# A change to a kernel

A Trainium2 kernel in Tile. Each change is traced through the code before it is run; then its result is given, and at the end why.

## The inputs

From the reference program:

~~~python
D_MODEL = 1024
BATCH = 1
SEQ = 256
DEPTH = 2
N_MIXERS = 2
N_RET_LAYERS = (DEPTH + 1) // 2
N_MLA_LAYERS = DEPTH // 2
ROPE_BASE = 10000.0
NORM_EPS = 1e-6
RET_HEADS = 4
RET_QK_DIM = D_MODEL // RET_HEADS
RET_V_DIM = 2 * RET_QK_DIM
RET_WIDTH = RET_HEADS * RET_V_DIM
RET_CHUNK = 128
MLA_HEADS = 16
MLA_NOPE = 128
MLA_ROPE = 64
MLA_V = 128
Q_LORA = 3 * D_MODEL // 4
KV_LORA = D_MODEL // 4
MLA_WIDTH = MLA_HEADS * MLA_V
Q_BLOCK = 128
PLE_DIM = 256
DEPTH_2 = 1
CONV_CH = D_MODEL // 2
CONV_K = 31
CONV_GROUPS = 8
POOL_CH = D_MODEL // 2
POOL_WINDOWS = (2, 4, 8, 16)
N_POOL_GROUPS = len(POOL_WINDOWS)
POOL_GROUP_CH = POOL_CH // N_POOL_GROUPS
POOL_GROUP_OUT = D_MODEL // N_POOL_GROUPS
N_BRANCH = 2
COL_A_VAL = CONV_CH
COL_A_GATE = 2 * CONV_CH
COL_POOL = 2 * CONV_CH + POOL_CH
COL_GATE_A = COL_POOL + D_MODEL
IN_COLS = COL_POOL + N_BRANCH * D_MODEL
D_FF = ((8 * D_MODEL // 3 + 127) // 128) * 128
FFN_K = 3
ALPHA = (2.0 * DEPTH_2) ** 0.25
LN_EPS = 1e-5
def setup_inputs(seed=0):
    out = dict(first_inputs(seed))
    for name, value in second_inputs(seed + 1).items():
        if name != "x":
            out[name + "_2"] = value
    return out
def setup_inputs(seed=0):
    import zlib
    import numpy as np
    out = dict(_drawn_inputs(seed))
    spreads = {}
    factors = {'post_norm_g': 2.781,
     'ret_gn_g': 3.234,
     'mla_q_norm_g': 5.723,
     'mla_kv_norm_g': 3.746,
     'b_ada_2': 8.0,
     'w_dw_a_2': 3.903,
     'b_dw_a_2': 8.0,
     'ln_a_g_2': 35.102,
     'ln_a_b_2': 64.0,
     'w_pw_a_2': 3.651,
     'pool_scale_2': 64.0,
     'ln1_b_2': 2.856,
     'b_dw_f_2': 27.409,
     'ln2_b_2': 2.832}
    for name, (base, spread) in spreads.items():
        noise = np.random.default_rng([zlib.crc32(name.encode()), seed]).standard_normal(out[name].shape)
        drawn = base * np.exp(spread * noise) if base else spread * noise
        out[name] = __import__('jax').numpy.asarray(drawn.astype(out[name].dtype))
    for name, factor in factors.items():
        out[name] = (out[name] * factor).astype(out[name].dtype)
    return out
~~~

## The kernel

This version passes the check below. Parts that the changes do not touch are left out, as marked.

~~~python
import math
from contextlib import ExitStack
import numpy as np
import concourse.bass as bass
import concourse.tile as tile
from concourse import mybir
from concourse._compat import with_exitstack
from concourse.masks import make_identity
F32 = mybir.dt.float32
F32R = mybir.dt.float32r
I32 = mybir.dt.int32
AF = mybir.ActivationFunctionType
ALU = mybir.AluOpType
ADD, SUB, MUL = ALU.add, ALU.subtract, ALU.mult
AX = mybir.AxisListType
P = 128
S = 256
D = 1024
DB = D // P
RMS_EPS = 1e-6
LN_EPS = 1e-5
ALPHA = 2.0 ** 0.25
NEG = -3.0e38
D_FF = 2816
FB = D_FF // P
NG = 258
VECS = [
# ... lines 28 to 32 left out
VOFF = {}
# ... lines 34 to 37 left out
NV = _o
CSTS = [("dmask", 4 * 384), ("causal", 256), ("rec", 64)]
COFF = {}
# ... lines 41 to 44 left out
NC = _o
def frequencies():
    f = np.empty((P, 2), np.float32)
    for c, half in ((0, 128), (1, 32)):
        e = np.arange(half, dtype=np.float32) / np.float32(half)
        f[:, c] = np.tile(10000.0 ** (-e.astype(np.float64)), P // half)
    return f
def constants():
# ... lines 53 to 64 left out
    cst[:, o + P:o + S] = np.where(k <= q, 0.0, NEG)
    o = COFF["rec"]
    for g, w in enumerate((2, 4, 8, 16)):
        cst[:, o + 16 * g:o + 16 * g + 16] = 1.0 / np.minimum(np.arange(16) + 1, w)
    return cst.astype(np.float32)
@with_exitstack
def tile_kernel(ctx, tc, order, xT, pT, pos, vec, cst, cv, rows, wada, wts, outT):
    nc = tc.nc
    V, A, T, G = nc.vector, nc.scalar, nc.tensor, nc.gpsimd
    cp = ctx.enter_context(tc.tile_pool(name="cp", bufs=1))
    hp_ = ctx.enter_context(tc.tile_pool(name="half", bufs=14))
    wp = ctx.enter_context(tc.tile_pool(name="wp", bufs=5))
    tp = ctx.enter_context(tc.tile_pool(name="tp", bufs=8))
    sp = ctx.enter_context(tc.tile_pool(name="sp", bufs=8))
    pp = ctx.enter_context(tc.tile_pool(name="pp", bufs=8, space=bass.MemoryType.PSUM))
    dp = ctx.enter_context(tc.tile_pool(name="dp", bufs=1, space=bass.MemoryType.DRAM))
    uid = [0]
    def nm(s):
        uid[0] += 1
        return f"{s}_{uid[0]}"
    def bank():
        return pp.tile([P, 512], F32, tag="bank", name=nm("ps"))
    def bank2():
        return bank().rearrange("p (b t) -> p b t", b=2)
    class Blk:
        def __init__(self, nb, dt=F32):
            self.t = [hp_.tile([P, 4, S], dt, tag="half", name=nm("half")) for _ in range((nb + 3) // 4)]
        def __getitem__(self, k):
            return self.t[k // 4][:, k % 4, :]
        def span(self, k, n):
            return self.t[k // 4][:, k % 4:k % 4 + n, :]
        def pair(self, i):
            return self.span(2 * i, 2)
    class Wide(Blk):
        def __init__(self, extra):
            self.t = [hp_.tile([P, 4, S + extra], F32, tag="half", name=nm("half")) for _ in range(2)]
    def two(nb):
        return Blk(nb, F32R), Blk(nb, F32R)
    def vtiles():
        return (hp_.tile([P, 2, 512], F32R, tag="half", name=nm("half")),
                hp_.tile([P, 512], F32, tag="half", name=nm("half")))
    def t2(dt=F32):
        return tp.tile([P, 2, S], dt, tag="t2", name=nm("t2"), bufs=6)
    def t1(dt=F32, tag="t1", bufs=8):
        return tp.tile([P, S], dt, tag=tag, name=nm("t1"), bufs=bufs)
    def small(n):
        return sp.tile([P, n], F32, tag="small", name=nm("sm"), bufs=8)
    class Seq:
        def __init__(self, entries, width=P, parts=True, ready=(), by=None):
            self.e, self.w, self.i, self.parts, self.ready, self.by = entries, width, 0, parts, list(ready), by
        def next(self):
            per = D // self.w
            s = self.i % per
            if s == 0:
                self.h, self.l = load(self.e[self.i:self.i + per], self.w, self.parts, self.ready.pop(0) if self.ready else None, self.by)
            self.i += 1
            sl = slice(s * self.w, (s + 1) * self.w)
            return self.h[:, sl], self.l[:, sl]
    def fetch(entries, width, parts=True, step=D, pinned=False):
        g = len(order)
        order.append((width, list(entries)))
        n = len(entries) * width
        tag, bufs = (("raw", 6), ("wh", 5), ("wl", 5))[0 if parts else [0, 1][g % len([0, 1])]]
        raw = wp.tile([P, D], F32, tag=tag, name=nm("raw"), bufs=bufs)
        for o in range(0, n, step):
            e = min(n, o + step)
            d = nc.sync.dma_start(out=raw[:, o:e], in_=wts[g, :, o:e])
            if pinned:
                tc.keep_in_program_order(d)
        return raw[:, :n]
    def load(entries, width, parts=True, raw=None, by=None):
        if raw is None:
            raw = fetch(entries, width, parts)
        if not parts:
            return raw, raw
        n = raw.shape[1]
        hi = wp.tile([P, D], F32R, tag="wh", name=nm("wh"), bufs=5)[:, :n]
        lo = wp.tile([P, D], F32R, tag="wl", name=nm("wl"), bufs=5)[:, :n]
# ... lines 143 to 145 left out
        else:
            A.copy(hi, raw)
        second.tensor_sub(lo, raw, hi.bitcast(F32))
        return hi, lo
    def nouter(name, ms, kbs, c0=0):
        return [(name, kb * P, c0 + m * P) for m in ms for kb in kbs]
    def split(hi, lo, src, scale=None):
        if scale is None:
            A.copy(hi, src)
            V.tensor_sub(lo, src, hi.bitcast(F32))
        else:
            A.activation(hi, src, AF.Copy, scale=scale)
            V.scalar_tensor_tensor(lo, src, scale, hi.bitcast(F32), MUL, SUB)
    clk = [0.0]
    queue = []
    busy = [False]
    def after(us, fn):
        queue.append((clk[0] + us, fn))
        queue.sort(key=lambda e: e[0])
    mods = {"rate": None, "last": 0.0, "n": 0}
    def mod_rate(us):
        mods["rate"], mods["last"] = us, clk[0]
    def tick(us):
        clk[0] += us
        if busy[0]:
            return
        busy[0] = True
        if mods["rate"] and clk[0] - mods["last"] >= mods["rate"] and mods["n"] < 41:
            mods["last"] = clk[0]
            ada()
        while queue and queue[0][0] <= clk[0]:
            queue.pop(0)[1]()
        busy[0] = False
    def drain():
        busy[0] = True
        while queue:
            due, fn = queue.pop(0)
            clk[0] = max(clk[0], due)
            fn()
        busy[0] = False
    def cols(r):
        return math.prod(r.shape[1:])
    def mm(ps, l, r, first, last):
        T.matmul(ps, l[0], r[0], start=first, stop=False)
        T.matmul(ps, l[0], r[1], start=False, stop=False)
        T.matmul(ps, l[1], r[0], start=False, stop=last)
        tick(3 * cols(r[0]) / 2400.0)
    def mm32(ps, w, r, first, last):
        T.matmul(ps, w, r, start=first, stop=last)
        tick(4 * r.shape[-1] / 2400.0)
    def rhs(pair, kb):
        return pair[0][kb], pair[1][kb]
    xt = Blk(DB)
    vc = cp.tile([P, NV], F32, name="vec")
    posi = tp.tile([P, S], I32, tag="t1", name="posi", bufs=8)
    cs = cp.tile([P, NC], F32, name="cst")
    def load_x(q):
        tc.keep_in_program_order(nc.sync.dma_start(out=xt.pair(q), in_=xT[:, 2 * q:2 * q + 2, :]))
    v0 = [("ret_in", kb * P, 2048) for kb in range(8)]
    tc.keep_in_program_order(nc.sync.dma_start(out=vc, in_=vec))
    load_x(0)
    v0raw = []
    for q in range(3):
        v0raw.append(fetch(v0[2 * q:2 * q + 2], 512, q >= 1, 512 if q == 0 else D, True))
        if q < 2:
            load_x(q + 1)
        if q == 1:
            load_x(3)
    tc.keep_in_program_order(nc.sync.dma_start(out=posi, in_=pos.partition_broadcast(P)))
    ident = cp.tile([P, P], F32, name="ident")
    make_identity(nc, ident)
    ones = cp.tile([P, P], F32, name="ones")
    V.memset(ones, 1.0)
    wu = bank()
    for _ in range(9):
        T.matmul(wu[:, :P], ones, ones, start=True, stop=True)
    eps_r = cp.tile([P, 1], F32, name="eps_r")
    V.memset(eps_r, RMS_EPS)
    eps_l = cp.tile([P, 1], F32, name="eps_l")
    V.memset(eps_l, LN_EPS)
    eps_a = cp.tile([P, 1], F32, name="eps_a")
    V.memset(eps_a, LN_EPS / ALPHA ** 2)
    A.copy(cp.tile([P, 1], F32, name="first"), eps_l)
    def col(name, i, n=1):
        o = VOFF[name] + i
        return vc[:, o:o + n]
    def cc(name, o, n):
        return cs[:, COFF[name] + o:COFF[name] + o + n]
    def sum_pairs(pairs, fold=False):
        tot = None
        for i, p in enumerate(pairs):
            sq = t2()
            A.activation(sq, p, AF.Square)
            if tot is None:
                tot = sq
            elif fold or i < len(pairs) - 1:
                V.tensor_add(tot, tot, sq)
        if fold:
            V.tensor_add(tot[:, 0, :], tot[:, 0, :], tot[:, 1, :])
            return [tot[:, 0:1, :]]
        return [tot, sq] if len(pairs) > 1 else [tot]
    def warm(x):
        A.activation(small(1), x, AF.Abs_reciprocal_sqrt, bias=eps_r)
    class Sums:
        def __init__(self, both, fold):
            self.both, self.fold, self.tot, self.own, self.ps = both, fold, None, False, None
        def feed(self, x):
            sq = t2()
            A.activation(sq, x, AF.Square)
            if self.tot is None:
                self.tot = [sq, x]
                return
            V.tensor_add(self.tot[0], self.tot[0], sq)
            if self.both:
                new = self.tot[1] if self.own else t2()
                V.tensor_add(new, self.tot[1], x)
                self.tot[1], self.own = new, True
        def put(self, pieces, first, last):
            for ps, p in zip(self.ps, pieces):
                n = p.shape[1]
                for b in range(n):
                    T.matmul(ps, ones, p[:, b, :], start=first and b == 0, stop=last and b == n - 1)
        def flush(self):
            if self.ps is not None:
                return
            self.ps = [bank()[:, :S] for _ in range(2 if self.both else 1)]
            warm(self.tot[0][:, 0, 0:1])
            for i, t in enumerate(self.tot if self.fold else []):
                if i == 0 or self.own:
                    V.tensor_add(t[:, 0, :], t[:, 0, :], t[:, 1, :])
                    self.tot[i] = t[:, 0:1, :]
            self.put(self.tot, True, False)
        def end(self, x, last):
            self.flush()
            sq = t2()[:, :x.shape[1], :]
            A.activation(sq, x, AF.Square)
            self.put([sq, x], False, last)
    def sum_mm(ps, pairs):
        bs = [p[:, b, :] for p in pairs for b in range(p.shape[1])]
        for k, x in enumerate(bs):
            T.matmul(ps, ones, x, start=(k == 0), stop=(k == len(bs) - 1))
    def newton(r0, ve, out, eps=None):
        t = t1()
        V.tensor_mul(t, r0, r0)
        u = t1()
        if eps is None:
            V.tensor_mul(u, ve, t)
        else:
            V.scalar_tensor_tensor(u, ve, eps, t, ADD, MUL)
        V.scalar_tensor_tensor(out, u, 3.0, r0, SUB, MUL)
        return out
    def rms_neg2(ps, n, out=None):
        ve = t1()
        V.tensor_scalar(ve, ps, 1.0 / n, RMS_EPS, MUL, ADD)
        r0 = t1()
        A.activation(r0, ps, AF.Abs_reciprocal_sqrt, bias=eps_r, scale=1.0 / n)
        return newton(r0, ve, t1(tag="nr", bufs=3) if out is None else out)
    def ln_stats(ps, n, eps=(eps_l, LN_EPS)):
        mu = t1(tag="mu", bufs=2)
        A.activation(mu, ps[0], AF.Copy, scale=1.0 / n)
        msq = t1()
        A.activation(msq, ps[0], AF.Square, scale=1.0 / n)
        var = t1()
        V.scalar_tensor_tensor(var, ps[1], 1.0 / n, msq, MUL, SUB)
        r0 = t1()
        A.activation(r0, var, AF.Abs_reciprocal_sqrt, bias=eps[0])
        return mu, newton(r0, var, t1(tag="nr", bufs=3), eps=eps[1])
    def bc2(t, n=2):
        return t.unsqueeze(1).to_broadcast([P, n, S])
    mod = cp.tile([P, 48], F32, name="mod")
    sc = cp.tile([P, D], F32, name="siluc")
    def ada_steps():
        def fetch(n):
            ch = sp.tile([P, D], F32, tag="ada1", name=nm("adach"), bufs=2)
            tc.keep_in_program_order(nc.sync.dma_start(out=ch, in_=wada[n * P:(n + 1) * P, :]))
            return ch
        have = [fetch(0), fetch(1)]
# ... lines 323 to 333 left out
    def every(us, n, step):
        def run():
            step()
            if n > 1:
                every(us, n - 1, step)
        after(us, run)
    def ada():
        mods["n"] += 1
        next(ada_it, None)
# ... lines 343 to 347 left out
    MAGIC = 1.5 * 2.0 ** 23
    def trig(fcol, cos_out, sin_out):
# ... lines 350 to 352 left out
        V.tensor_scalar(n, ang, 1.0 / two_pi, MAGIC, MUL, ADD)
        V.tensor_scalar(n, n, MAGIC, None, SUB)
        r = t1()
        V.scalar_tensor_tensor(r, n, -C1, ang, MUL, ADD)
# ... lines 357 to 362 left out
        q = t1()
        V.scalar_tensor_tensor(q, r, math.pi / 2, w, ADD, SUB)
        V.tensor_scalar(q, q, math.pi, -math.pi, ALU.min, ALU.max)
        A.activation(cos_out, q, AF.Sin)
    cosT = cp.tile([P, S], F32, name="cosT")
    sinT = cp.tile([P, S], F32, name="sinT")
    cos4 = cp.tile([P, S], F32, name="cos4")
    sin4 = cp.tile([P, S], F32, name="sin4")
    def prenorm(x, layer, then):
        pair = two(DB)
        for b in range(DB):
            split(pair[0][b], pair[1][b], x[b], col("pre_norm_g", layer * 8 + b))
        def squares():
            sq = sum_pairs([x.pair(b) for b in range(4)], layer == 1)
            after(3.9 if layer else 1.64, lambda: stats(sq))
        def stats(sq):
            ps = bank()[:, :S]
            sum_mm(ps, sq)
            then(rms_neg2(ps, D))
        after(3.33, squares)
        return pair
    rot = tp.tile([P, 2, S], F32, tag="rot", name="rot", bufs=2)
    cosR, sinR = rot[:, 0, :], rot[:, 1, :]
    rc = cp.tile([P, 2], F32, name="rc")
    cosT = t2()
    r0 = {}
    def have_r0(nr):
        r0["nr"] = nr
        for b in range(2):
            dg = t1()
            V.scalar_tensor_tensor(dg[:, :P], ident, -0.5, nr[:, b * P:(b + 1) * P], MUL, MUL, accum_out=rc[:, b:b + 1])
        V.scalar_tensor_tensor(cosR, cosT[:, 0, :], -0.5, nr, MUL, MUL)
        V.scalar_tensor_tensor(sinR, cosT[:, 1, :], -0.5, nr, MUL, MUL)
# ... lines 396 to 398 left out
    xp = prenorm(xt, 0, have_r0)
    after(3.72, lambda: trig(col("freq", 0), cosT[:, 0, :], cosT[:, 1, :]))
    after(21.4, lambda: tc.keep_in_program_order(nc.sync.dma_start(out=cs, in_=cst)))
    def trig4():
        trig(col("freq", 1), cos4, sin4)
        for q in (0, 2):
            V.tensor_scalar(sin4[32 * q:32 * q + 32, :], sin4[32 * q:32 * q + 32, :], -1.0, None, MUL)
    def silu_c():
        tc.keep_in_program_order(nc.sync.dma_start(out=sc, in_=cv.partition_broadcast(P)))
        A.activation(sc, sc, AF.Silu)
    after(12.0, silu_c)
    after(18.0, ada)
    after(30.0, lambda: mod_rate(10))
    after(40.0, trig4)
    ret_g = two(16)
    rs = [dict() for _ in range(4)]
    def ret_v(h):
# ... lines 416 to 426 left out
        v0, v1 = rs[h]["v"] = vtiles()
        split(v0[:, 0, :], v0[:, 1, :], psv[0], rc[:, 0:1])
        A.activation(v1, psv[1], AF.Copy, scale=rc[:, 1:2])
    def ret_gate(h):
        sg = rs[h]["sg"] = Blk(4)
        seq = Seq(nouter("ret_in", range(32 + 4 * h, 36 + 4 * h), range(8)))
        for hf in range(2):
            ps = bank2()
            for b in range(2):
                for kb in range(8):
                    mm(ps[:, b, :], seq.next(), rhs(xp, kb), kb == 0, kb == 7)
            gr = t2()
            V.scalar_tensor_tensor(gr, ps, -0.5, bc2(r0["nr"]), MUL, MUL)
            A.activation(sg.pair(hf), gr, AF.Silu)
    def ret_qk(h):
        for t in range(2):
# ... lines 443 to 452 left out
            if t == 0:
                parts = t2(F32R), t2(F32R)
                split(*parts, r)
            else:
                kp = t2(F32R)
                parts = [kp[:, i, :].rearrange("p (b t) -> p b t", b=2) for i in range(2)]
                split(*parts, r[:, :, :P])
            rs[h][t] = *parts, r
    def ret_scores(h):
# ... lines 462 to 467 left out
        am = tp.tile([P, 384], F32, tag="am", name=nm("am"), bufs=2)
        V.tensor_mul(am, psa[:, :384], cc("dmask", h * 384, 384))
        ah = tp.tile([P, S], F32R, tag="ah", name=nm("ah"), bufs=2)
        al = tp.tile([P, S], F32R, tag="al", name=nm("al"), bufs=2)
        split(ah, al, am[:, :S])
        rs[h]["a"] = ah, al, am[:, S:]
    def ret_av(h):
# ... lines 475 to 478 left out
        for hf in range(2):
            ps = bank2()
            for b in range(2):
                vs = slice((2 * hf + b) * P, (2 * hf + b + 1) * P)
                mm(ps[:, b, :], (v0[:, 0, vs], v0[:, 1, vs]), (ah, al), True, False)
                mm32(ps[:, b, P:], v1[:, vs], a1, False, True)
            pss.append(ps)
        sq = sum_pairs(pss, True)
        for m in range(4):
            V.scalar_tensor_tensor(sg[m], pss[m // 2][:, m % 2, :], col("ret_gn_g", 4 * h + m), sg[m], MUL, MUL)
        def gn():
            pst = bank()[:, :S]
            sum_mm(pst, sq)
            nrg = rms_neg2(pst, 512)
            for hf in range(2):
                sl = sg.pair(hf)
                V.scalar_tensor_tensor(sl, sl, -0.5, bc2(nrg), MUL, MUL)
                split(ret_g[0].pair(2 * h + hf), ret_g[1].pair(2 * h + hf), sl)
        after(7.0, gn)
    for h in range(4):
        ret_v(h)
        ret_qk(h)
        after(7.0, lambda h=h: ret_scores(h))
        ret_gate(h)
        after(2.04, lambda h=h: ret_av(h))
    def out_proj(name, pairs, ka, rate, done, layer):
        ys = proj_banks()
        mod_rate(rate)
        seq = Seq(nouter(name, range(8), range(ka)) + nouter(name, range(8), range(ka, 16)))
        for m in range(8):
            for kb in range(ka):
                mm(ys.at(m), seq.next(), rhs(pairs, kb), ys.starts(m) and kb == 0, False)
        drain()
        mod_rate(None)
        prep = ple_proj(layer)
        for m in range(8):
            for kb in range(ka, 16):
                mm(ys.at(m), seq.next(), rhs(pairs, kb), False, kb == 15 and ys.ends(m))
            if ys.ends(m):
                done(m, ys)
        return ys, prep
    class proj_banks:
        def __init__(self):
            self.b = [bank2() for _ in range(5)]
        def starts(self, m):
            return m % 2 == 0 or m == 7
        def at(self, m):
            return self.b[m // 2][:, m % 2, :] if m < 7 else self.b[4][:, 0, :]
        def ends(self, m):
            return m % 2 == 1 or m == 6
        def piece(self, m):
            return self.b[m // 2] if m < 6 else self.b[m - 3][:, 0:1, :]
    def proj_sums(both, get, key):
        sums = Sums(both, 0)
        def done(m, ys):
            x = get(m, ys)
            if m < 6:
                sums.feed(x)
                if m == 5:
                    after({"r": 2.0, "m": 0.96}[key], sums.flush)
            elif m == 6:
                after({"r": 1.28, "m": 1.06}[key], lambda: sums.end(x, False))
            else:
                drain()
                sums.end(x, True)
        return sums, done
    pgh = cp.tile([P, 16], F32, name="pgh")
    V.tensor_scalar(pgh, col("post_norm_g", 0, 16), -0.5, None, MUL)
    def post(x, ys, sums, layer, prepared, seen=None):
        x1 = Blk(DB)
        def scaled(ks):
            for k in ks:
                A.activation(x1[k], ys.at(k), AF.Copy, scale=pgh[:, layer * 8 + k:layer * 8 + k + 1])
        scaled(range(3))
        nry = rms_neg2(sums.ps[0], D)
        scaled(range(3, DB))
        prj = prepared()
        x1p = two(DB)
        for k, n in ((0, 1), (1, 1), (2, 2), (4, 2), (6, 1), (7, 1)):
            V.tensor_mul(x1.span(k, n), x1.span(k, n), bc2(nry, n))
            V.tensor_add(x1.span(k, n), x1.span(k, n), x.span(k, n))
            split(x1p[0].span(k, n), x1p[1].span(k, n), x1.span(k, n))
        x2 = Blk(DB)
        def fin(ps, k, n):
            sgm = t2()[:, :n, :]
            A.activation(sgm, ps, AF.Sigmoid)
            V.tensor_mul(sgm, sgm, prj.span(k, n))
            V.tensor_add(x2.span(k, n), sgm, x1.span(k, n))
            if seen:
                seen(x2.span(k, n), k)
        half_outer(f"ple_gate{layer}", x1p, fin)
        return x2
    def half_outer(name, xpair, fin, nk=8):
        seq = Seq([(name, kb * P, m * P) for kb in range(nk) for m in range(4)] + nouter(name, range(4, 8), range(nk)))
        ps = [bank2() for _ in range(2)]
# ... lines 574 to 584 left out
    def ple_proj(layer):
        php = [tp.tile([P, 2, S], F32R, tag="fa", name=nm("php"), bufs=3) for _ in range(2)]
        raw = t2()
        nc.gpsimd.dma_start(out=raw, in_=pT[:, 2 * layer:2 * layer + 2, :])
        split(php[0], php[1], raw)
        def prepared():
            seq = Seq(nouter(f"ple_proj{layer}", range(8), range(2)))
            tiles = [seq.next() for _ in range(16)]
            prj = Blk(DB)
            for i in range(4):
                ps = bank2()
                for b in range(2):
                    for kb in range(2):
                        mm(ps[:, b, :], tiles[(2 * i + b) * 2 + kb], (php[0][:, kb, :], php[1][:, kb, :]), kb == 0, kb == 1)
                A.copy(prj.pair(i), ps)
            return prj
        return prepared
    sums, done = proj_sums(False, lambda m, ys: ys.piece(m), "r")
    ys, prep = out_proj("ret_out", ret_g, 12, 1.8, done, 0)
    xt = post(xt, ys, sums, 0, prep)
    gq = cp.tile([P, 8], F32, name="gq")
    V.tensor_scalar(gq[:, :6], col("mla_q_norm_g", 0, 6), 0.25 * 192.0 ** -0.5, None, MUL)
    V.tensor_scalar(gq[:, 6:], col("mla_kv_norm_g", 0, 2), 0.25, None, MUL)
    nr2 = cp.tile([P, S], F32, name="nr2")
    krs = t1(tag="krs", bufs=1)
    kr = [tp.tile([P, 2, S], F32R, tag="rot", name=nm("kr"), bufs=2) for _ in range(2)]
    def rope4(src, put):
        sw = t1()
        for q in range(4):
            A.copy(sw[32 * q:32 * q + 32, :], src[32 * (q ^ 1):32 * (q ^ 1) + 32, :])
        a = t1()
        V.tensor_mul(a, src, cos4)
        V.tensor_mul(sw, sw, sin4)
        V.tensor_add(a, a, sw)
        put(a)
    def put_kr(a):
        for e in range(2):
            own, other = slice(64 * e, 64 * e + 64), slice(64 - 64 * e, 128 - 64 * e)
            for part in kr:
                nc.gpsimd.memset(part[other, e, :].bitcast(F32), 0.0)
            split(kr[0][own, e, :], kr[1][own, e, :], a[own])
    r1 = {}
    def have_r1(nr):
        r1["nr"] = nr
        V.tensor_mul(nr2, nr, nr)
    lat = two(8)
    def lora(banks, sq, n, first):
# ... lines 632 to 637 left out
        A.activation(rs0, v, AF.Abs_reciprocal_sqrt, bias=eps_r)
# ... lines 639 to 641 left out
        for i in range(nt):
            cr = t1()
            V.scalar_tensor_tensor(cr, banks[i // 2][:, i % 2, :], gq[:, first + i:first + i + 1], rr, MUL, MUL)
            split(lat[0][first + i], lat[1][first + i], cr)
    pskr = bank()[:, :S]
    pskv = bank2()
# ... lines 648 to 654 left out
    rope4(krs, put_kr)
    sqkv = sum_pairs([pskv], True)
    after(3.5, lambda: lora([pskv], sqkv, 256, 6))
    cqb = []
    seq = Seq(nouter("mla_in", range(6), range(8)))
    for i in range(3):
        ps = bank2()
# ... lines 662 to 664 left out
        cqb.append(ps)
    cqs = sum_pairs(cqb, True)
    after(4.0, lambda: lora(cqb, cqs, 768, 0))
    sgs = {}
    seq_g = Seq(nouter("mla_in", range(16), range(8), 1088))
    def mla_gate(p):
        if p % 2 == 0:
            sgs[p // 2] = Blk(4)
        ps = bank2()
        for b in range(2):
            for kb in range(8):
                mm(ps[:, b, :], seq_g.next(), rhs(xp, kb), kb == 0, kb == 7)
        gr = t2()
        V.scalar_tensor_tensor(gr, ps, -0.5, bc2(r1["nr"]), MUL, MUL)
        A.activation(sgs[p // 2].pair(p % 2), gr, AF.Silu)
    mla_g = two(16)
    causal = cc("causal", 0, 256)
    def lat_rhs(kb, first=0):
        return lat[0][first + kb], lat[1][first + kb]
# ... lines 684 to 687 left out
    def mla_proj(p):
        st = hd[p]
        psr = bank()[:, :S]
        for kb in range(6):
            mm(psr, seq_q.next(), lat_rhs(kb), kb == 0, kb == 5)
        qr = st["qr"] = (t1(F32R, "qrh", 2), t1(F32R, "qrl", 2))
        rope4(psr, lambda a: split(qr[0], qr[1], a))
        psq = bank2()
        for b in range(2):
            for kb in range(6):
                mm(psq[:, b, :], seq_q.next(), lat_rhs(kb), kb == 0, kb == 5)
        qk0 = st["qk0"] = t2().rearrange("p x (b t) -> p x b t", b=2)
        qp = t2(F32R).rearrange("p x (b t) -> p x b t", b=2)
        qn = st["qn"] = [qp[:, i] for i in range(2)]
        split(*qn, psq[:, :, P:])
        A.copy(qk0[:, 0], psq[:, :, :P])
        psk = bank2()
        for b in range(2):
            for kb in range(2):
                mm(psk[:, b, :], seq_k.next(), lat_rhs(kb, 6), kb == 0, kb == 1)
        kn = st["kn"] = (t2(F32R), t2(F32R))
        split(kn[0], kn[1], psk)
        A.copy(qk0[:, 1], psk[:, :, :P])
        psv = bank2()
        ws = [seq_v.next() for _ in range(2)]
        for b in range(2):
            bs = slice(b * P, (b + 1) * P)
            for kb in range(2):
                c = lat_rhs(kb, 6)
                mm(psv[:, b, :], (c[0][:, bs], c[1][:, bs]), ws[kb], kb == 0, kb == 1)
        v = st["v"] = t2(F32R), t1()
        split(v[0][:, 0, :], v[0][:, 1, :], psv[:, 0, :])
        A.copy(v[1], psv[:, 1, :])
    def mla_scores(p):
        st = hd[p]
        qn, kn, qr, qk0 = st["qn"], st["kn"], st["qr"], st["qk0"]
        st["p"] = []
        ps0 = bank()[:, :S].rearrange("p (e t) -> p e t", e=2)
        mm(ps0, (qr[0][:, :P], qr[1][:, :P]), (kr[0][:, :, :P], kr[1][:, :, :P]), True, False)
        ps1 = bank2()
        mm(ps1, (qr[0][:, P:], qr[1][:, P:]), kr, True, False)
        for e in range(2):
            mm32(ps0[:, e, :], qk0[:, 0, e, :], qk0[:, 1, e, :], False, e == 1)
        for e in range(2):
            mm(ps1[:, e, :], (qn[0][:, e, :], qn[1][:, e, :]), (kn[0][:, e, :], kn[1][:, e, :]), False, e == 1)
        for e in range(2):
            sm = tp.tile([P, 384], F32, tag="am", name=nm("sm"), bufs=2)
            mx = small(2)
            V.tensor_tensor_reduce(sm[:, :P], ps0[:, e, :], causal[:, P:], 1.0, NEG, ADD, ALU.max, mx[:, 0:1])
            V.tensor_tensor_reduce(sm[:, P:], ps1[:, e, :], causal, 1.0, NEG, ADD, ALU.max, mx[:, 1:2])
            ngm = small(2)
            V.tensor_scalar(ngm, mx, -1.0, None, MUL)
            ssum = small(2)
            A.activation(sm[:, :P], sm[:, :P], AF.Exp, bias=ngm[:, 0:1], accum_out=ssum[:, 0:1])
            A.activation(sm[:, P:], sm[:, P:], AF.Exp, bias=ngm[:, 1:2], accum_out=ssum[:, 1:2])
            rin = small(2)
            V.reciprocal(rin, ssum)
            for i, part in enumerate((sm[:, :P], sm[:, P:])):
                if 0 >> (2 * (p > 3) + i) & 1:
                    A.activation(part, part, AF.Copy, scale=rin[:, i:i + 1])
                else:
                    V.tensor_scalar(part, part, rin[:, i:i + 1], None, MUL)
            st["p"].append(sm)
        after(8.8, lambda: mla_turn(p))
    def mla_turn(p):
        st = hd[p]
        st["a"] = []
        for e in range(2):
            sm = st["p"][e]
            pst = bank()
            for i in range(3):
                T.transpose(pst[:, i * P:(i + 1) * P], sm[:, i * P:(i + 1) * P], ident)
            ah = tp.tile([P, S], F32R, tag="ah", name=nm("ah"), bufs=2)
            al = tp.tile([P, S], F32R, tag="al", name=nm("al"), bufs=2)
            split(ah, al, pst[:, :S])
            a1 = tp.tile([P, P], F32, tag="a1", name=nm("a1"), bufs=2)
            A.copy(a1, pst[:, S:384])
            st["a"].append((ah, al, a1))
        after(3.2, lambda: mla_av(p))
    def mla_av(p):
        st = hd[p]
        v0, v1 = st["v"]
        pso = bank2()
        for e in range(2):
            ah, al, a1 = st["a"][e]
            vs = slice(e * P, (e + 1) * P)
            mm(pso[:, e, :], (v0[:, 0, vs], v0[:, 1, vs]), (ah, al), True, False)
            mm32(pso[:, e, P:], v1[:, vs], a1, False, True)
        gt = t2()
        V.tensor_mul(gt, pso, sgs[p // 2].pair(p % 2))
        split(mla_g[0].pair(p), mla_g[1].pair(p), gt)
    mod_rate(7.61)
    ng = 0
    for p in range(8):
        while ng < [3, 4, 6, 8, 8, 8, 8, 8][p]:
            mla_gate(ng)
            ng += 1
        if p == 4:
            mod_rate(12.84)
        mla_proj(p)
        after(3.07, lambda p=p: mla_scores(p))
    sums, done = proj_sums(False, lambda m, ys: ys.piece(m), "m")
    ys, prep = out_proj("mla_out", mla_g, 12, 2.27, done, 1)
    sumt = Sums(True, 1)
    st = {}
    def seen(x, k):
        if k < 6:
            sumt.feed(x)
            if k == 4:
                after(4.16, sumt.flush)
        elif k == 6:
            after(2.2, lambda: sumt.end(x, False))
        else:
            after(2.3, lambda: stats_in(x))
    def stats_in(x):
        sumt.end(x, True)
        st["in"] = ln_stats(sumt.ps[::-1], D)
    xt = post(xt, ys, sums, 1, prep, seen)
    while mods["n"] < 41:
        ada()
    s1 = cp.tile([P, 16], F32, name="s1")
    ms = cp.tile([P, 16], F32, name="ms")
    def mod_scales(w):
        sl = slice(8 * w, 8 * w + 8)
        V.tensor_scalar(s1[:, sl], mod[:, 8 + 24 * w:16 + 24 * w], 1.0, None, ADD)
        V.tensor_scalar(ms[:, sl], s1[:, sl], -0.5, None, MUL)
    lng = cp.tile([P, 20], F32, name="lng")
    for i, n, c in ((0, "ln1_g_2", 8), (16, "ln_a_g_2", 4)):
        V.tensor_scalar(lng[:, i:i + c], col(n, 0, c), -0.5, None, MUL)
    def modulate(x, which, mu, nrl, pairs, pair, raw=None):
        shift = mod[:, 24 * which:24 * which + 8]
        for i in pairs:
            t = t2()
            V.tensor_sub(t, x.pair(i), bc2(mu))
            V.tensor_mul(t, t, bc2(nrl))
            for b in range(2):
                k = 2 * i + b
                m1 = ms[:, 8 * which + k:8 * which + k + 1]
                A.activation(pair[0][k], t[:, b, :], AF.Identity, bias=shift[:, k:k + 1], scale=m1)
                if raw is None:
                    full = t[:, b, :]
                    V.tensor_scalar(full, t[:, b, :], m1, shift[:, k:k + 1], MUL, ADD)
                else:
                    full = raw[k]
                    A.activation(full, t[:, b, :], AF.Identity, bias=shift[:, k:k + 1], scale=m1)
                V.tensor_sub(pair[1][k], full, pair[0][k].bitcast(F32))
    def ahead(extra):
        w = Wide(len(extra))
        for c, src in enumerate(extra):
            for h in range(2):
                A.copy(w.t[h][:, :, S + c], src[:, 4 * h:4 * h + 4])
        return w
    def ahead_mm(name, tiles, w, n, k_outer=4):
        first, rest = tiles[:k_outer], tiles[k_outer:]
        seq = Seq([(name, kb * P, m * P) for kb in range(8) for m in first] + nouter(name, rest, range(8)), parts=False)
        banks = [bank()[:, :S + n] for _ in first]
        for kb in range(8):
            for b in banks:
                mm32(b, seq.next()[0], w[kb], kb == 0, kb == 7)
        for _ in rest:
            banks.append(bank()[:, :S + n])
            for kb in range(8):
                mm32(banks[-1], seq.next()[0], w[kb], kb == 0, kb == 7)
        return banks
    def k_outer(name, tiles, pair):
        seq = Seq([(name, kb * P, m * P) for kb in range(8) for m in tiles])
        banks = [bank2() for _ in range(len(tiles) // 2)]
        for kb in range(8):
            for i in range(len(tiles)):
                mm(banks[i // 2][:, i % 2, :], seq.next(), rhs(pair, kb), kb == 0 and i % 2 == 0, kb == 7 and i % 2 == 1)
        return banks
# ... lines 859 to 862 left out
    pab = ahead_mm("w_in2", [0, 4, 1, 5], xs, 2)
    mu, nrl = st["in"]
    hraw = Blk(DB)
    hp = two(DB)
    modulate(xt, 0, mu, nrl, range(3), hp, hraw)
    def ahead_out(ps):
        u = small(2)
        A.activation(u, ps[:, S:S + 2], AF.Copy, scale=-1.0)
        w = small(1)
        A.copy(w, ps[:, S + 1:S + 2])
        t = t1()
        V.scalar_tensor_tensor(t, mu, u[:, 0:1], ps[:, :S], MUL, ADD)
        V.scalar_tensor_tensor(t, t, -0.5, nrl, MUL, MUL)
        return t, w
    apad = sp.tile([P, 4, 30 + S], F32, tag="ada1", name="apad", bufs=2)
    nc.gpsimd.memset(apad[:, :, :30], 0.0)
    def ptile():
        t = sp.tile([P, 16 + S], F32, tag="lv", name=nm("lv"), bufs=2)
        nc.gpsimd.memset(t[:, :16], 0.0)
        return t
    upt = sp.tile([P, 4, 16 + S], F32, tag="ada0", name="upad", bufs=1)
    nc.gpsimd.memset(upt[:, :, :16], 0.0)
    up = [upt[:, g, :] for g in range(4)]
    acc = Blk(4)
    accp = [bank2() for _ in range(2)]
    def conv_steps():
        n = 0
        for i0 in (0, 2):
            own = accp[i0 // 2]
            for k in range(31):
                w = [col("w_dw_a_2", 4 * k + i) for i in (i0, i0 + 1)]
                to = acc.pair(i0 // 2) if k == 30 else own
                n += 14
                if k == 0:
                    for b in range(2):
                        A.activation(own[:, b, :], apad[:, i0 + b, 0:S], AF.Identity, bias=col("b_dw_a_2", i0 + b), scale=w[b])
                elif n >= 16:
                    t = t2()
                    for b in range(2):
                        A.activation(t[:, b, :], apad[:, i0 + b, k:k + S], AF.Copy, scale=w[b])
                    V.tensor_add(to, own, t)
                else:
                    for b in range(2):
                        V.scalar_tensor_tensor(to[:, b, :], apad[:, i0 + b, k:k + S], w[b], own[:, b, :], MUL, ADD)
                n %= 16
                if i0 == 2 and k == 2:
                    ln_a_first()
                if i0 == 2 and k == 30:
                    after(0.6, ln_a)
                yield
    conv_it = conv_steps()
    def conv():
        next(conv_it, None)
    def glu(ps, i):
        sgm = t1()
        A.activation(sgm, ps[:, 1, :], AF.Sigmoid)
        V.tensor_mul(apad[:, i, 30:], ps[:, 0, :], sgm)
    def glu_ahead(i):
        gt, gw = ahead_out(pab[2 * i + 1])
        A.activation(gt, gt, AF.Sigmoid, bias=gw)
        vt, vw = ahead_out(pab[2 * i])
        V.scalar_tensor_tensor(apad[:, i, 30:], vt, vw, gt, ADD, MUL)
    glu_ahead(0)
    glu_ahead(1)
    modulate(xt, 0, mu, nrl, range(3, 4), hp, hraw)
    every(0.9, 62, conv)
    pab = k_outer("w_in2", [2, 6, 3, 7], hp)
    for i in (2, 3):
        glu(pab[i - 2], i)
    def in_tile(ps, m, parts, by=None):
        seq = Seq(nouter("w_in2", [m], range(8)), parts=parts, by=by)
        for kb in range(8):
            if parts:
                mm(ps, seq.next(), rhs(hp, kb), kb == 0, kb == 7)
            else:
                mm32(ps, seq.next()[0], hraw[kb], kb == 0, kb == 7)
    for i in range(2):
        ps = bank2()
        for b in range(2):
            in_tile(ps[:, b, :], 8 + 2 * i + b, i > 0, (G, G))
        for b in range(2):
            A.copy(up[2 * i + b][:, 16:], ps[:, b, :])
    pq = Blk(4)
    def pool(g):
        w = 2 << g
        s = up[g]
        for i in range(g + 1):
            n = ptile()
            G.tensor_add(n[:, 16:], s[:, 16:], s[:, 16 - (1 << i):16 + S - (1 << i)])
            s = n
        V.scalar_tensor_tensor(pq[g][:, 16:], s[:, 32:], 1.0 / w, up[g][:, 32:], MUL, SUB)
        f = small(16)
        V.tensor_mul(f, s[:, 16:32], cc("rec", 16 * g, 16))
        V.tensor_sub(pq[g][:, 0:16], f, up[g][:, 16:32])
        split(pqp[0][g], pqp[1][g], pq[g])
    yap = two(4)
    la = {}
    def ln_a_first():
        la["ps"] = bank()[:, :S], bank()[:, :S]
        sq = t2()
        A.activation(sq, acc.pair(0), AF.Square)
        def sums():
            for ps, q in zip(la["ps"], (acc.pair(0), sq)):
                for b in range(2):
                    T.matmul(ps, ones, q[:, b, :], start=(b == 0), stop=False)
        after(2.0, sums)
    def ln_a():
        sq = t2()
        A.activation(sq, acc.pair(1), AF.Square)
        for ps, q in zip(la["ps"], (acc.pair(1), sq)):
            for b in range(2):
                T.matmul(ps, ones, q[:, b, :], start=False, stop=(b == 1))
        mu, nrl = ln_stats(la["ps"], 512)
        for i in range(2):
            t = t2()
            V.tensor_sub(t, acc.pair(i), bc2(mu))
            V.tensor_mul(t, t, bc2(nrl))
            for b in range(2):
                k = 2 * i + b
                A.activation(t[:, b, :], t[:, b, :], AF.Silu, bias=col("ln_a_b_2", k), scale=lng[:, 16 + k:17 + k])
                split(yap[0][k], yap[1][k], t[:, b, :])
    pqp = two(4)
    for g in range(4):
        after(6.4 * g + 3.54, lambda g=g: pool(g))
    sab = Blk(16)
    def pool_out():
        seq = Seq([("w_pool", 0, m * P) for m in range(8)])
        for i in range(4):
            ps = bank2()
            for b in range(2):
                mm(ps[:, b, :], seq.next(), rhs(pqp, i), True, True)
            for b in range(2):
                k = 2 * i + b
                V.scalar_tensor_tensor(sab[8 + k], ps[:, b, :], col("pool_scale_2", k), sab[8 + k], MUL, MUL)
    for i in range(8):
        j = (i + 4) % 8
        ps = bank2()
        for b in range(2):
            in_tile(ps[:, b, :], 12 + 2 * j + b, i not in (0, 4, 7), (G, G) if i % 2 else None)
        A.activation(sab.pair(j), ps, AF.Sigmoid)
        if i == 3:
            pool_out()
    drain()
    mgp = two(DB)
    def fin_pw(ps, k, n):
        t = t2()[:, :n, :]
        V.tensor_mul(t, ps, sab.span(k, n))
        V.tensor_add(t, t, sab.span(8 + k, n))
        split(mgp[0].span(k, n), mgp[1].span(k, n), t)
    half_outer("w_pw", yap, fin_pw, 4)
    z = Blk(DB)
    ga = cp.tile([P, 8], F32, name="ga")
    V.tensor_scalar(ga, mod[:, 16:24], 1.0 / ALPHA, None, MUL)
    mod_scales(1)
    gs = cp.tile([P, 8], F32, name="gs")
    V.tensor_mul(gs, s1[:, 8:16], col("ln1_g_2", 0, 8))
    ge = small(24)
    V.tensor_scalar(ge[:, 0:8], gs, -1.0, None, MUL)
    V.scalar_tensor_tensor(ge[:, 8:16], s1[:, 8:16], -0.5, col("ln1_b_2", 0, 8), MUL, MUL)
    V.tensor_scalar(ge[:, 16:24], s1[:, 8:16], 0.5, None, MUL)
    zs = ahead([ge[:, 0:8], ge[:, 8:16], ge[:, 16:24], mod[:, 24:32]])
    sumz = Sums(True, 1)
    def fin_mix(ps, k0, n):
        for b in range(n):
            k = k0 + b
            V.scalar_tensor_tensor(z[k], ps[:, b, :], ga[:, k:k + 1], xt[k], MUL, ADD)
            A.activation(zs[k][:, :S], z[k], AF.Copy, scale=gs[:, k:k + 1])
        if n == 2:
            sumz.feed(z.span(k0, 2))
            if k0 == 4:
                after(4.16, sumz.flush)
        else:
            if k0 == 7:
                drain()
                after(2.03, lambda: (sumz.end(z.span(7, 1), True), ln_1()))
            else:
                after(1.0, lambda: sumz.end(z.span(6, 1), False))
    def ln_affine(src, stats, gi, bname, dst, dve, lag, then):
        mu, nrl = stats
        pieces = ((0, 2), (2, 2), (4, 2), (6, 1), (7, 1)) if lag else [(0, 1), (1, 1), (2, 2), (4, 2), (6, 1), (7, 1)]
        for i, (k, n) in enumerate(pieces):
            t = t2()[:, :n, :]
            sub = V.tensor_sub(t, src.span(k, n), bc2(mu, n))
            if i >= 9:
                tc.keep_in_program_order(sub)
            V.tensor_mul(t, t, bc2(nrl, n))
            for b in range(n):
# ... lines 1050 to 1054 left out
            if lag and i:
                then(*pieces[i - 1])
            if not lag or i == len(pieces) - 1:
                then(k, n)
    x1 = Blk(DB)
    sumx = Sums(True, 0)
    def ln_2():
        sumx.flush()
        for k in (6, 7):
            sumx.end(x1.span(k, 1), k == 7)
        st["x1"] = ln_stats(sumx.ps[::-1], D)
    def ln_1():
        st["z"] = ln_stats(sumz.ps[::-1], D, (eps_a, LN_EPS / ALPHA ** 2))
        def part(k, n):
            if n == 2:
                sumx.feed(x1.span(k, 2))
        ln_affine(z, st["z"], 0, "ln1_b_2", x1, [1, 3, 5, 7], True, part)
        after(10.0, ln_2)
    half_outer("w_out2", mgp, fin_mix)
    NA = 3
    pup = ahead_mm("w_up", [m for i in range(NA) for m in (i, FB + i)], zs, 4)
    mu1, nr1 = st["z"]
    drain()
    mu2, nr2x = st["x1"]
    hp = two(DB)
    modulate(x1, 1, mu2, nr2x, range(4), hp)
    fa = [tp.tile([P, 2, S + 4], F32, tag="fa", name=nm("fa"), bufs=3) for _ in range(NA)]
    for i in range(NA):
        for b in range(2):
            A.copy(fa[i][:, b, :], pup[2 * i + b])
    def up_ahead(i):
        t = t2()
        for b in range(2):
            src = fa[i][:, b, :]
            v = t[:, b, :]
            V.scalar_tensor_tensor(v, src[:, :S], 0.25, tok[0], MUL, MUL)
            for j in range(3):
                V.scalar_tensor_tensor(v, tok[j + 1], src[:, S + j:S + j + 1], v, MUL, ADD)
            V.tensor_scalar(v, v, src[:, S + 3:S + 4], None, ADD)
            yield
        up_tail(i, t)
        yield
# ... lines 1097 to 1114 left out
    def up_tail(i, ps):
        t = t2()
        for b in range(2):
            m = b * FB + i
            w = [col("w_dw_f_2", 44 * k + m) for k in range(3)]
            A.activation(t[:, b, :], ps[:, b, :], AF.Identity, bias=col("b_dw_f_2", m), scale=w[2])
            V.scalar_tensor_tensor(t[:, b, 1:], ps[:, b, :S - 1], w[1], t[:, b, 1:], MUL, ADD)
            V.scalar_tensor_tensor(t[:, b, 2:], ps[:, b, :S - 2], w[0], t[:, b, 2:], MUL, ADD)
        A.activation(t[:, 1, :], t[:, 1, :], AF.Gelu_apprx_tanh)
        f = t1()
        V.tensor_mul(f, t[:, 0, :], t[:, 1, :])
        split(fp[0][i], fp[1][i], f)
    fp = two(FB)
    ups = k_outer("w_up", [NA, FB + NA, NA + 1, FB + NA + 1], hp)
# ... lines 1129 to 1132 left out
        ps = bank2()
# ... lines 1134 to 1137 left out
    late = late_steps()
    after(1.12, lambda: every(2.6, 3 * NA + 8, lambda: next(late)))
    kbs = list(range(NA, FB)) + list(range(NA))
    ka = 17
    seq = Seq([("w_down", kb * P, 512 * n) for kb in kbs for n in range(2)], 512)
    chunks = [[(0, 512), (512, 512)], [(0, 512), (512, 256), (768, 256)]]
    ps = {(tb, o): bank()[:, :w] for tb in range(2) for o, w in chunks[tb]}
    ws = {}
    def down(tb, o, w, kb):
        if kb not in ws:
            ws[kb] = [seq.next() for _ in range(2)]
        b = slice(tb * P, (tb + 1) * P)
        parts = [part[:, o % 512:o % 512 + w] for part in ws[kb][o // 512]]
        mm(ps[tb, o], (fp[0][kb][:, b], fp[1][kb][:, b]), parts, kb == kbs[0], kb == kbs[-1])
# ... lines 1152 to 1156 left out
    def row(src):
        t = hp_.tile([P, D], F32, tag="half", name=nm("half"))
        nc.gpsimd.dma_start(out=t, in_=src.partition_broadcast(P))
        return t
    g2 = dp.tile([D], F32, name="g2")
# ... lines 1162 to 1164 left out
    A.activation(lnr, lnr, AF.Copy, scale=-0.5)
    for tb in range(2):
        zt = [t2().rearrange("p b t -> p (b t)") for _ in range(2)]
        nb = 2 if tb == 0 else 4
        bn = small(6 * nb).rearrange("p (n s) -> p n s", n=nb)
        for o, w in chunks[tb]:
            xT = bank()[:, :w]
# ... lines 1172 to 1179 left out
            for q in range(o, o + w, step):
                V.bn_stats(bn[:, q // step, :], t[:, q - o:q - o + step])
        mv = small(2)
        V.bn_aggr(mv, bn)
        r0 = small(1)
        A.activation(r0, mv[:, 1:2], AF.Abs_reciprocal_sqrt, bias=eps_l)
        sq, r = small(1), small(1)
        V.tensor_mul(sq, r0, r0)
        V.scalar_tensor_tensor(sq, mv[:, 1:2], LN_EPS, sq, ADD, MUL)
        V.scalar_tensor_tensor(r, sq, 3.0, r0, SUB, MUL)
        if tb == 0:
            nmr = small(1)
            V.scalar_tensor_tensor(nmr, mv[:, 0:1], -1.0, r, MUL, MUL)
        for n in range(2):
# ... lines 1194 to 1198 left out
            else:
                V.scalar_tensor_tensor(zt[n], zt[n], mv[:, 0:1], lnr[:, c], SUB, MUL)
                V.scalar_tensor_tensor(zt[n], zt[n], r, lnb[:, c], MUL, ADD)
            nc.sync.dma_start(out=outT[tb, :, c], in_=zt[n])
def kernel(**inputs):
    import concourse.bacc as bacc
    from concourse.bass_utils import run_bass_kernel_spmd
    a = {n: np.asarray(v) for n, v in inputs.items()}
    def blocks(m):
        t, f = m.shape
        return np.ascontiguousarray(m.T.reshape(f // P, P, t).transpose(1, 0, 2))
    vec = np.empty((P, NV), np.float32)
    vec[:, VOFF["freq"]:VOFF["freq"] + 2] = frequencies()
    for n, c in VECS[:-1]:
        vec[:, VOFF[n]:VOFF[n] + c] = a[n].reshape(c, P).T
    mla_in = a["mla_w_in"][0]
    rope_cols = mla_in[:, 1024:1088]
# ... lines 1216 to 1247 left out
    aps = [nc.dram_tensor(f"in_{n}", *shapes[n], kind="ExternalInput").ap() for n in arrays]
    out = nc.dram_tensor("out_0", (2, P, D), F32, kind="ExternalOutput").ap()
# ... lines 1250 to 1262 left out
~~~

## The check

Each version is built for the chip and then run in the instruction-level simulator with its race detector on. The run must end, and the outputs must be finite and agree with the reference within bounds. A version can fail by a data race, a semaphore race, a deadlock, NaN or inf, wrong values, a read of memory that it has not written, or a refusal by the build. The simulator fills memory that was never written with NaN and refuses most reads of bytes that still belong to an earlier tile. Tile gives a tile its slot at its first write; tiles of one tag take their slots in the order in which the code first writes them, while other ready work may be reordered; a deadlock over slots is found when the kernel is built.

## Change 1, to the kernel above

~~~diff
--- before.py
+++ after.py
@@ -202,7 +202,9 @@
     def load_x(q):
         tc.keep_in_program_order(nc.sync.dma_start(out=xt.pair(q), in_=xT[:, 2 * q:2 * q + 2, :]))
     v0 = [("ret_in", kb * P, 2048) for kb in range(8)]
-    tc.keep_in_program_order(nc.sync.dma_start(out=vc, in_=vec))
+    def load_vec(a, b):
+        tc.keep_in_program_order(nc.sync.dma_start(out=vc[:, a:b], in_=vec[:, a:b]))
+    load_vec(0, 16)
     load_x(0)
     v0raw = []
     for q in range(3):
@@ -211,6 +213,7 @@
             load_x(q + 1)
         if q == 1:
             load_x(3)
+            load_vec(16, NV)
     tc.keep_in_program_order(nc.sync.dma_start(out=posi, in_=pos.partition_broadcast(P)))
     ident = cp.tile([P, P], F32, name="ident")
     make_identity(nc, ident)
@@ -247,8 +250,9 @@
     def warm(x):
         A.activation(small(1), x, AF.Abs_reciprocal_sqrt, bias=eps_r)
     class Sums:
-        def __init__(self, both, fold):
-            self.both, self.fold, self.tot, self.own, self.ps = both, fold, None, False, None
+        def __init__(self, both, fold, table=True):
+            self.both, self.fold, self.table = both, fold, table
+            self.tot, self.own, self.ps = None, False, None
         def feed(self, x):
             sq = t2()
             A.activation(sq, x, AF.Square)
@@ -269,7 +273,8 @@
             if self.ps is not None:
                 return
             self.ps = [bank()[:, :S] for _ in range(2 if self.both else 1)]
-            warm(self.tot[0][:, 0, 0:1])
+            if self.table:
+                warm(self.tot[0][:, 0, 0:1])
             for i, t in enumerate(self.tot if self.fold else []):
                 if i == 0 or self.own:
                     V.tensor_add(t[:, 0, :], t[:, 0, :], t[:, 1, :])
@@ -788,19 +793,18 @@
         after(3.07, lambda p=p: mla_scores(p))
     sums, done = proj_sums(False, lambda m, ys: ys.piece(m), "m")
     ys, prep = out_proj("mla_out", mla_g, 12, 2.27, done, 1)
-    sumt = Sums(True, 1)
+    sumt = Sums(True, 1, False)
     st = {}
     def seen(x, k):
         if k < 6:
             sumt.feed(x)
-            if k == 4:
-                after(4.16, sumt.flush)
-        elif k == 6:
-            after(2.2, lambda: sumt.end(x, False))
         else:
-            after(2.3, lambda: stats_in(x))
-    def stats_in(x):
-        sumt.end(x, True)
+            st[k] = x
+        if k == 7:
+            after(2.3, stats_in)
+    def stats_in():
+        for k in (6, 7):
+            sumt.end(st[k], k == 7)
         st["in"] = ln_stats(sumt.ps[::-1], D)
     xt = post(xt, ys, sums, 1, prep, seen)
     while mods["n"] < 41:
@@ -939,7 +943,7 @@
     for i in range(2):
         ps = bank2()
         for b in range(2):
-            in_tile(ps[:, b, :], 8 + 2 * i + b, i > 0, (G, G))
+            in_tile(ps[:, b, :], 8 + 2 * i + b, False)
         for b in range(2):
             A.copy(up[2 * i + b][:, 16:], ps[:, b, :])
     pq = Blk(4)
@@ -950,11 +954,11 @@
             n = ptile()
             G.tensor_add(n[:, 16:], s[:, 16:], s[:, 16 - (1 << i):16 + S - (1 << i)])
             s = n
-        V.scalar_tensor_tensor(pq[g][:, 16:], s[:, 32:], 1.0 / w, up[g][:, 32:], MUL, SUB)
-        f = small(16)
-        V.tensor_mul(f, s[:, 16:32], cc("rec", 16 * g, 16))
-        V.tensor_sub(pq[g][:, 0:16], f, up[g][:, 16:32])
-        split(pqp[0][g], pqp[1][g], pq[g])
+        G.tensor_scalar(pq[g][:, 16:], s[:, 32:], 1.0 / w, None, MUL)
+        G.tensor_mul(pq[g][:, :16], s[:, 16:32], cc("rec", 16 * g, 16))
+        G.tensor_sub(pq[g], pq[g], up[g][:, 16:])
+        A.copy(pqp[0][g], pq[g])
+        G.tensor_sub(pqp[1][g], pq[g], pqp[0][g].bitcast(F32))
     yap = two(4)
     la = {}
     def ln_a_first():
@@ -983,7 +987,7 @@
                 split(yap[0][k], yap[1][k], t[:, b, :])
     pqp = two(4)
     for g in range(4):
-        after(6.4 * g + 3.54, lambda g=g: pool(g))
+        after(4.6 * g + 3.54, lambda g=g: pool(g))
     sab = Blk(16)
     def pool_out():
         seq = Seq([("w_pool", 0, m * P) for m in range(8)])
@@ -998,7 +1002,7 @@
         j = (i + 4) % 8
         ps = bank2()
         for b in range(2):
-            in_tile(ps[:, b, :], 12 + 2 * j + b, i not in (0, 4, 7), (G, G) if i % 2 else None)
+            in_tile(ps[:, b, :], 12 + 2 * j + b, i not in (4, 7), (G, G) if i in (0, 1, 3, 5) else None)
         A.activation(sab.pair(j), ps, AF.Sigmoid)
         if i == 3:
             pool_out()
~~~

### Trace

**Step 1. Hunks in order.**
- `load_vec(0, 16)`, later `load_vec(16, NV)`: the load of `vc` becomes two DMAs on disjoint columns.
- `Sums(..., table=True)`: `flush` runs `warm` only if `table`; this touches tag "small".
- `sumt = Sums(True, 1, False)`, `seen`, `stats_in`: the flush and both `end` calls move to one callback; touches tag "t2", two PSUM banks and dict `st`.
- `in_tile` for `up`: both trips use `parts=False`; touches tags "raw", "wh" and buffer `hraw`.
- `pool`: the arithmetic moves from `V` to `G`; touches `pq`, `pqp`, "lv"; the "small" tile `f` goes.
- Pool spacing 6.4 becomes 4.6.
- Gate loop: `i=0` becomes split with `(G, G)`.

**Step 2. Split of `vc`.** Could a reader of `vc` precede the second DMA? `load_vec(16, NV)` is emitted at `q == 1`, inside the loop before `ident`. The first printed readers, `col(...)` in `prenorm` and `trig(col("freq", 0)...)`, come later. Columns 0..16 and 16..NV together cover the tile. Tile orders each read behind the writes it overlaps, whichever queue engine finishes first, so no order between the two DMAs is needed. The layout of `VECS` is left out, but it affects only the waiting time.

**Step 3. `warm` removed for `sumt`.** `warm` writes a throwaway `small(1)` that nothing reads. Per the Trainium skill's ScalarE page, the compiler's back end places a table load before an activation that needs one. The later `Abs_reciprocal_sqrt` in `ln_stats` therefore does not rest on it.

**Step 4. `sumt` by hand.** The interior of `half_outer` is partly left out; its callers handle k = 0, 2, 4 two wide and 6, 7 one wide.
- k=0: `tot = [sq, x]`. k=2: `tot[0]` grows and a new t2 becomes `tot[1]`, `own` True. k=4: both grow.
- k=6: `st[6] = x`. k=7: `st[7] = x`, and `after(2.3, stats_in)`.
- `stats_in`: `end(st[6], False)` first calls `flush`, which sets `self.ps`, folds both totals to one block, and puts them with `first=True`, so each bank gets one start. `end(st[7], True)` gives the stop.

Keys 6 and 7 do not collide with "in", "z" or "x1", and the `st` inside `mla_*` functions is local.

Is `st["in"]` set before `mu, nrl = st["in"]`? `ahead_mm` issues 4 tiles x 8 blocks of `mm32` at 4*258/2400 = 0.43 us, 13.8 us in all, above 2.3. The callback fires around the sixth matmul.

**Step 5. Slots held longer by `sumt`.** "t2" has 6 slots. The two totals now stay until the flush, past the `sgm` tiles of k=6 and 7. That leaves 4 free slots for `sgm` and the two `sq` tiles, each released by its own nearby reader. Slots come from a free pool, so no later tile must take a total's slot. The `x` spans live in `x2`, which stays alive as `xt`.

PSUM: `ahead_mm` writes its 4 banks within its first four matmuls, then `flush` takes 2. That is 6 of 8, and the earlier `half_outer` banks are released by the sigmoid reads already emitted. Each sum owns a bank, so its start cannot clear another open group's bits. The possible deadlock does not appear.

**Step 6. `up` with `parts=False`.** `load` returns `raw, raw`, and `mm32` takes `seq.next()[0]`, fp32 against fp32 `hraw[kb]`. `hraw` is written for pairs 0..2 and then `range(3, 4)`, all before the `up` loop. One fetch of 1024 columns per `in_tile` remains, so `g` and its parity for later groups do not shift. `i=1`, b=0 and b=1 run one after the other in one bank; the start of b=1 clears bits, not the data of the finished b=0. fp32 replaces a three-term split, so accuracy does not fall.

**Step 7. Gate loop.** `i=0` now uses `hp`, live until i=6 in any case. `hraw` still ends at i=7. `(G, G)` goes through `load`, whose choosing lines are left out; the same pair serves i=1, 3, 5. Operands there are SBUF tiles, legal for GpSimd.

**Step 8. `pool` arithmetic.** Shapes: `pq[g][:, 16:]` 240, `s[:, 32:]` 272-32 = 240; the first 16 from `s[:, 16:32]` times 16 reciprocals; then 256 minus `up[g][:, 16:]`, 256. The whole of `pq[g]` is written before the in-place subtraction. The value equals the old one up to one rounding. No operand is in PSUM.

Are consecutive `G` instructions a hazard? The GPSIMD page warns that they are no barrier between cores, but each core keeps its own 16 partitions, all operands share partitions, and Tile places waits on dependencies. `A.copy` waits for `G`, and the last `G.tensor_sub` waits for `A.copy`; both depend only on earlier code. `pqp[1]` is written as F32R.

"lv" has 2 slots. For g=3, four tiles: the third reuses the first's slot, free after the second add. The final `s` is released by the scalar and rec multiplies, ahead of the next pool's memset. Bytes 0..16 are cleared in `ptile`.

**Step 9. Timing of `pool(3)` against `pool_out`.** It is due at 4.6*3 + 3.54 = 17.34 us after queueing, and queueing follows both `up` trips, so every `up[g]` is written. Trips i=0..3 are all split now: 16*0.32 = 5.12 us each, 20.48 in all. All four pools therefore precede `pool_out`, with 3 us to spare. In the old code, 22.74 against 22.19 was met inside `pool_out`; the new order is safer.

**Step 10. "half" slots, 14.** At the i=2 sigmoid: `xt` 2, `hraw` 2, `hp` 4, `pq` 1, `pqp` 2, `acc` 1, `sab` 2, which is 14. `sab.t[0]` first appears at i=4, after `pool(3)` lets `pq` go and `pool_out` lets `pqp` go. Then `sab` 4 with `acc`, `xt`, `hraw` and `hp` is 13. `yap` needs 2 in `ln_a`, near i=7; `hp` is last read by the i=6 matmuls, which need no `yap`. Even if `ln_a` came before the i=6 sigmoid, it holds 12 + 2, and the next `sab` slot comes from `hp`. The modelled time of `up` plus the gates stays 58.05 us, since one trip swapped modes in each, so the conv callbacks keep their places.

**Step 11. Weighing.** No fault follows from the printed lines. The riskiest access is the late `sumt` flush, closed by its 2.3 us delay against 13.8 us of `ahead_mm`. The next is `pool_out` reading `pqp`, closed by 17.34 < 20.48. The forecast is that the version should pass, with residual doubt over the left-out lines of `load` and the builder's rules for GpSimd forms.

Verdict before the run: it passes the check (chance of passing: 86 in 100).

### Result

The version passed the check. It also gave the right result on a Trainium2 chip.

## Why change 1 passed

A near version read memory that it had not written, or went out of bounds:

~~~text
RuntimeError: Attempt to read data for sbuf tensor half_1213_6795 (id: 1069) accessed memory that's potentially conflicting with
  - half_1081_6061 (line 91, id: 949)
~~~

From that version to this one:

~~~diff
--- before.py
+++ after.py
@@ -988,5 +988,5 @@
     pqp = two(4)
     for g in range(4):
-        after(6.4 * g + 3.54, lambda g=g: pool(g))
+        after(4.6 * g + 3.54, lambda g=g: pool(g))
     sab = Blk(16)
     def pool_out():
~~~

The easiest break is `pool_out` reading `pqp` block 3 before `pool(3)` is emitted. Tile orders a read only behind writes the code emits earlier.

Emission follows `tick`. After the `up` loop, gate trips 0 to 3 are all split: 4 × 16 × 0.32 = 20.48 us. `pool_out` spends six more `mm` calls (1.92) before `rhs(pqp, 3)`, so block 3 is first read at 22.40 and again at 22.72. With `after(6.4 * g + 3.54, ...)`, `pool(3)` is due at 22.74, after both reads. With `4.6 * g` it is due at 17.34 and fires at about 17.60, in trip 3.

The near version differs only in that line. Its message, a "half" tile read that conflicts with an earlier "half" tile, fits: `pqp` took its slot when `pool(0)` wrote, and block 3 still held older bytes. The pair is likely `pqp`'s high part and an earlier owner of the slot; the message gives no source names.

Before change 1, trip 0 was unsplit: 6.83 + 15.36 = 22.19, so `pool(3)` fired after two `mm` calls of `pool_out`, ahead of block 3's read at 24.11. The rule comes from the code's clock; the message shows its breach.

The trace in hindsight. The forecast was right. Step 9 decided it: 17.34 against 20.48 recounts, and so does the old 22.74 against 22.19. It did not work out that the old spacing fails under the new gate modes (22.74 after 22.40).

Step 10 is off slightly: "stays 58.05 us" should be 58.03 (13.65 + 30.72 + 13.65), equal before and after, `pool_out` excluded. Its slot counts, 14, 13 and 12 + 2, recount. Step 8's "Bytes 0..16" are the first 16 fp32 columns, 64 bytes per partition; its conclusion stands.

Step 11's "riskiest access is the late `sumt` flush" misranks: that has 2.3 against 13.8, while the near version failed on the pool delay.

Steps 4 and 5 leaned on left-out `half_outer` lines, step 7 on `load`; the run settles those doubts, as it does the GpSimd forms of step 8.

To carry over. When a change alters matmul modes in code that emits callbacks by a modelled clock, recount the clock at each consumer's first read of each block and compare it with the producer's due time.
